# A change to a kernel

A Trainium2 kernel in Tile. Each change is traced through the code before it is run; then its result is given, and at the end why.

## The inputs

From the reference program:

~~~python
D_MODEL = 2048
BATCH = 1
SEQ = 256
DEPTH = 2
N_MIXERS = 2
NORM_EPS = 1e-6
SSD_EXPAND = 2
SSD_D_INNER = SSD_EXPAND * D_MODEL
SSD_HEAD_DIM = 64
SSD_N_HEADS = SSD_D_INNER // SSD_HEAD_DIM
SSD_N_GROUPS = 8
SSD_HEADS_PER_GROUP = SSD_N_HEADS // SSD_N_GROUPS
SSD_D_STATE = 128
SSD_CONV_WIDTH = 4
SSD_CHUNK = 128
SSD_CONV_DIM = SSD_D_INNER + 2 * SSD_N_GROUPS * SSD_D_STATE
SSD_IN_DIM = SSD_D_INNER + SSD_CONV_DIM + SSD_N_HEADS
DA_N_HEADS = 16
DA_HEAD_DIM = D_MODEL // DA_N_HEADS // 2
DA_V_DIM = 2 * DA_HEAD_DIM
Q_BLOCK = 128
D_FF = -(-8 * D_MODEL // (3 * 256)) * 256
kernel_name = "hybrid_ssd_diffattn_sandwich"
_drawn_inputs = setup_inputs
def setup_inputs(seed: int = 0) -> dict:
    key = jax.random.key(seed)
    ks = jax.random.split(key, 24)
    n_ssd = (DEPTH + 1) // 2
    n_att = DEPTH // 2
    f32 = jnp.float32
    def nrm(k, shape, scale):
        return jax.random.normal(k, shape, f32) * scale
    def gain(k, shape):
        return 1.0 + 0.02 * jax.random.normal(k, shape, f32)
    dt = jnp.exp(jax.random.uniform(ks[12], (n_ssd, SSD_N_HEADS), f32)
                 * (math.log(0.1) - math.log(0.001)) + math.log(0.001))
    return {
        "x": jax.random.normal(ks[0], (BATCH, SEQ, D_MODEL), f32),
        "norm_mix_pre": gain(ks[1], (DEPTH, D_MODEL)),
        "norm_mix_post": gain(ks[2], (DEPTH, D_MODEL)),
        "norm_ffn_pre": gain(ks[3], (DEPTH, D_MODEL)),
        "norm_ffn_post": gain(ks[4], (DEPTH, D_MODEL)),
        "ffn_w_gate": nrm(ks[5], (DEPTH, D_MODEL, D_FF), D_MODEL ** -0.5),
        "ffn_w_up": nrm(ks[6], (DEPTH, D_MODEL, D_FF), D_MODEL ** -0.5),
        "ffn_w_down": nrm(ks[7], (DEPTH, D_FF, D_MODEL), D_FF ** -0.5),
        "ssd_w_in": nrm(ks[8], (n_ssd, D_MODEL, SSD_IN_DIM), D_MODEL ** -0.5),
        "ssd_conv_w": nrm(ks[9], (n_ssd, SSD_CONV_WIDTH, SSD_CONV_DIM), SSD_CONV_WIDTH ** -0.5),
        "ssd_conv_b": nrm(ks[10], (n_ssd, SSD_CONV_DIM), 0.02),
        "ssd_dt_bias": dt + jnp.log(-jnp.expm1(-dt)),
        "ssd_a_log": jnp.log(jax.random.uniform(ks[11], (n_ssd, SSD_N_HEADS), f32, 1.0, 16.0)),
        "ssd_d": gain(ks[13], (n_ssd, SSD_N_HEADS)),
        "ssd_norm": gain(ks[14], (n_ssd, SSD_D_INNER)),
        "ssd_w_out": nrm(ks[15], (n_ssd, SSD_D_INNER, D_MODEL), SSD_D_INNER ** -0.5),
        "da_w_qkv": nrm(ks[16], (n_att, D_MODEL, 3 * D_MODEL), D_MODEL ** -0.5),
        "da_lambda_q1": nrm(ks[17], (n_att, DA_HEAD_DIM), 0.1),
        "da_lambda_k1": nrm(ks[18], (n_att, DA_HEAD_DIM), 0.1),
        "da_lambda_q2": nrm(ks[19], (n_att, DA_HEAD_DIM), 0.1),
        "da_lambda_k2": nrm(ks[20], (n_att, DA_HEAD_DIM), 0.1),
        "da_subln": gain(ks[21], (n_att, DA_V_DIM)),
        "da_w_out": nrm(ks[22], (n_att, D_MODEL, D_MODEL), D_MODEL ** -0.5),
    }
def setup_inputs(seed=0):
    import zlib
    import numpy as np
    out = dict(_drawn_inputs(seed))
    spreads = {}
    factors = {'norm_ffn_post': 3.293,
     'ssd_d': 10.078,
     'da_lambda_k1': 11.421,
     'da_lambda_q2': 4.13,
     'da_lambda_k2': 6.134,
     'da_subln': 40.672}
    for name, (base, spread) in spreads.items():
        noise = np.random.default_rng([zlib.crc32(name.encode()), seed]).standard_normal(out[name].shape)
        drawn = base * np.exp(spread * noise) if base else spread * noise
        out[name] = __import__('jax').numpy.asarray(drawn.astype(out[name].dtype))
    for name, factor in factors.items():
        out[name] = (out[name] * factor).astype(out[name].dtype)
    return out
~~~

## The kernel

This version passes the check below. Parts that the changes do not touch are left out, as marked.

~~~python
import math
from collections import deque
from contextlib import ExitStack
import concourse.bass as bass
import concourse.tile as tile
from concourse import mybir
from concourse._compat import with_exitstack
from concourse.masks import make_causal_mask, make_identity, make_upper_triangular
F32 = mybir.dt.float32
F32R = mybir.dt.float32r
AF = mybir.ActivationFunctionType
ALU = mybir.AluOpType
AX = mybir.AxisListType
P = 128
S = 256
NT = 2
D = 2048
KD = D // P
DI = 4096
NH = 64
FF = 5632
NFC = FF // 512
EPS = 1e-6
LAMBDA_INIT = 0.8 - 0.6 * math.exp(-0.3)
NEG = -1e30
WARM = 15
LAG = 4
LAG2 = 2
SEVEN = (2, 4, 6)
SEVEN_G = (2, 3, 4, 6)
SEVEN_F = (3, 2, 4, 6)
PARTS = [((10, 0, 1), (20, 0, 21, 1, 2, 3), {0: (21, 2), 2: (0, 21, 2)}),
# ... lines 33 to 35 left out
def trunk_kernel(ctx, tc, x_rows, x_cols, vec_cols, vec64, post_rows, lam_rows,
# ... lines 37 to 39 left out
    PSUM = bass.MemoryType.PSUM
    const = ctx.enter_context(tc.tile_pool(name="const", bufs=1))
    small = ctx.enter_context(tc.tile_pool(name="small", bufs=2))
    gapp = ctx.enter_context(tc.tile_pool(name="gapp", bufs=1))
    gap1 = gapp.tile([P, 8], F32, name="gap1")
    nc.gpsimd.memset(gap1, 0.0)
    mpool = ctx.enter_context(tc.tile_pool(name="mpool", bufs=2))
    actp = ctx.enter_context(tc.tile_pool(name="actp", bufs=8))
    rawp = ctx.enter_context(tc.tile_pool(name="rawp", bufs=3))
    ssd_ctx = ExitStack()
    hlA = ssd_ctx.enter_context(tc.tile_pool(name="hlA", bufs=4))
    accp = ctx.enter_context(tc.tile_pool(name="accp", bufs=4, space=PSUM))
    auxp = ctx.enter_context(tc.tile_pool(name="auxp", bufs=4, space=PSUM))
    dramp = ctx.enter_context(tc.tile_pool(name="dramp", bufs=1, space=bass.MemoryType.DRAM))
    def aux(name):
        return auxp.tile([P, 512], F32, tag="aux", name=name)
    ident = const.tile([P, P], F32, name="ident")
    make_identity(nc, ident)
    cols = const.tile([P, vec_cols.shape[1]], F32, name="cols")
    nc.scalar.dma_start(cols, vec_cols)
    o = 0
    def take(n):
        nonlocal o
        o += n
        return cols[:, o - n:o]
# ... lines 65 to 70 left out
    mhalf = const.tile([P, 1], F32, name="mhalf")
    nc.vector.memset(mhalf, -0.5)
    table = const.tile([P, 1], F32, name="table")
    nc.scalar.activation(table, mhalf, AF.Exp)
    def rstd_of(ss, n, name, eps=EPS):
        w = ss.shape[1]
        ms = small.tile([P, w], F32, tag=f"ms{w}", name=f"ms_{name}", bufs=4)
        nc.vector.tensor_scalar(ms, ss, 1.0 / n, eps, op0=ALU.mult, op1=ALU.add)
        r = small.tile([P, w], F32, tag=f"rs{w}", name=f"rs_{name}", bufs=6)
        e = mhalf if w == 1 else mhalf.to_broadcast([P, w])
        nc.gpsimd.tensor_tensor(r, ms, e, op=ALU.pow)
        return r
    gap0 = const.tile([P, 88], F32, name="gap0")
    nc.gpsimd.memset(gap0, 0.0)
    xT = [const.tile([P, 4, 2, S], F32R, name=f"xT{n}") for n in range(4)]
    xT_hi, xT_lo = [x[:, :, 0] for x in xT], [x[:, :, 1] for x in xT]
    def x_stat(kt, t):
        sl = slice(t * P, (t + 1) * P)
        return xT_hi[kt // 4][:, kt % 4, sl], xT_lo[kt // 4][:, kt % 4, sl]
# ... lines 90 to 93 left out
    def raw_tile():
        deep[1] += 1
        if deep[0] and deep[1] % 5 in (1, 3):
            return mpool.tile([P, 4, 512], F32, tag="m", name="rawm")
        return rawp.tile([P, 4, 512], F32, tag="raw", name="raw")
    def load(src):
        raw = rawp.tile([P, 4, 512], F32, tag="raw", name="raw")
        nc.sync.dma_start(raw, src)
        return raw
    fine = [1]
    def prep(raw, scale=None):
# ... lines 105 to 107 left out
        hi = hl[0].tile([P, w, 512], F32R, tag="hi", name=f"hi{i}")
        lo = hl[0].tile([P, w, 512], F32R, tag="lo", name=f"lo{i}")
# ... lines 110 to 121 left out
    def halves(src, scale=None, raw=None):
        raw = load(src) if raw is None else raw
        w = hl[1]
        for e in range(0, 4, w):
            hi, lo = prep(raw[:, e:e + w], scale and scale[e:e + w])
            for k in range(0, w, 2):
                yield hi[:, k:k + 2], lo[:, k:k + 2]
    deferred = []
    step_no = [0]
    def later(k, fn):
        at = step_no[0] + k
        i = len(deferred)
        while i and deferred[i - 1][0] > at:
            i -= 1
        deferred.insert(i, (at, fn))
    def tick():
        step_no[0] += 1
        while deferred and deferred[0][0] <= step_no[0]:
            deferred.pop(0)[1]()
    def lookup(dct, key):
        while key not in dct:
            deferred.pop(0)[1]()
        return dct[key]
    def flush(keep=0):
        while len(pending) > keep:
            pending.popleft()()
    def mv(blocks, stat, evac, lag, scale=None, loaded=(), cut=False):
        acc = {}
        last = 2 * len(blocks) - 1
        def run(i, t, hi, lo):
            if i == 0:
                acc[t] = accp.tile([P, 512], F32, tag="acc", name="acc")
            end = cut and i == last and t == 1
            if end:
                evac(t, acc[t])
            for cs in (slice(0, 256), slice(256, 512)) if end else (slice(0, 512),):
                if end:
                    acc[t] = accp.tile([P, 512], F32, tag="acc", name="acc")
                for j in range(2):
                    xh, xl = stat(i, j, t)
                    for q, (a, b) in enumerate(((xh, hi), (xh, lo), (xl, hi))):
                        nc.tensor.matmul(acc[t][:, cs], a, b[:, j, cs],
                                         start=((i == 0 or end) and j == 0 and q == 0),
                                         stop=(i == last - (cut and t == 1 and not end) and j == 1 and q == 2))
                if end:
                    evac(t, acc[t], cs)
            if i == last and not end:
                evac(t, acc[t])
        for b, src in enumerate(blocks):
            raw = loaded[b] if b < len(loaded) else None
            sc = scale(2 * b) + scale(2 * b + 1) if scale else None
            for i, (hi, lo) in enumerate(halves(src, sc, raw), 2 * b):
                run(i, 0, hi, lo)
                pending.append(lambda i=i, hi=hi, lo=lo: run(i, 1, hi, lo))
                flush(lag)
                tick()
    def mvs(jobs, order, stat, lag):
        acc = {}
        def run(job, i, t, hi, lo):
            blocks, evac = jobs[job]
            last = 2 * len(blocks) - 1
            if i == 0:
                acc[job, t] = accp.tile([P, 512], F32, tag="acc", name="acc")
            for j in range(2):
                xh, xl = stat(i, j, t)
                for q, (a, b) in enumerate(((xh, hi), (xh, lo), (xl, hi))):
                    nc.tensor.matmul(acc[job, t], a, b[:, j], start=(i == 0 and j == 0 and q == 0),
                                     stop=(i == last and j == 1 and q == 2))
            if i == last:
                evac(t, acc[job, t])
        for job, b in order:
            for i, (hi, lo) in enumerate(halves(jobs[job][0][b]), 2 * b):
                run(job, i, 0, hi, lo)
                pending.append(lambda job=job, i=i, hi=hi, lo=lo: run(job, i, 1, hi, lo))
                flush(lag)
                tick()
    def ws(blocks, evac):
        flush()
        acc = [accp.tile([P, 512], F32, tag="acc", name="acc") for _ in range(4)]
        last = 2 * len(blocks) - 1
        for i, (hi, lo) in enumerate(h for src in blocks for h in halves(src)):
            for ct in range(4):
                cs = slice(ct * P, (ct + 1) * P)
                for j in range(2):
                    kt = i * 2 + j
                    x = xT[kt // 4][:, kt % 4]
                    nc.tensor.matmul(acc[ct], hi[:, j, cs], x.rearrange("p a s -> p (a s)"),
                                     start=(i == 0 and j == 0), stop=False)
                    nc.tensor.matmul(acc[ct][:, :S], lo[:, j, cs], x[:, 0], start=False,
                                     stop=(i == last and j == 1))
                if i == last:
                    evac(ct, acc[ct][:, :S], acc[ct][:, S:])
            tick()
    def pair(blocks, stat, seven, form, done):
        flush()
        acc = {}
        end = len(blocks) - 1
        def mm(k, st, hi, lo, last):
            first = k not in acc
            if first:
                acc[k] = (auxp.tile([P, 512], F32, tag="aux", name="cp") if isinstance(k, str) else
                          accp.tile([P, 512], F32, tag="acc", name="acc"))
            for q, (a, b) in enumerate(((st[0], hi), (st[0], lo), (st[1], hi))):
                nc.tensor.matmul(acc[k], a, b, start=first and q == 0, stop=last and q == 2)
        ss = {}
        for kp, src in enumerate(blocks):
# ... lines 228 to 232 left out
            if kp not in seven:
                hi, lo = prep(raw)
                for t in range(NT):
                    for c, e in ((0, 2), (1, 0)):
                        for j in range(2):
                            mm((t, c), stat(kp, j, t), hi[:, e + j], lo[:, e + j], kp == end and j == 1)
                        if kp == end:
                            done(t, c, acc[(t, c)], ss)
                    tick()
                continue
            last = kp == seven[-1]
            hi, lo = prep(raw[:, 1:4])
            sh = hl[0].tile([P, 4, 512], F32R, tag="hi", name=f"sh{seq[0]}")
            sl = hl[0].tile([P, 4, 512], F32R, tag="lo", name=f"sl{seq[0]}")
            nc.vector.tensor_tensor(raw[:, 2], raw[:, 2], raw[:, 0], op=ALU.add)
            nc.scalar.copy(sh[:, 0], raw[:, 0])
            nc.scalar.copy(sh[:, 2], raw[:, 2])
            nc.vector.tensor_tensor(raw[:, 1], raw[:, 2], raw[:, 1], op=ALU.subtract)
            nc.scalar.copy(sh[:, 1], raw[:, 1])
            nc.vector.tensor_tensor(raw[:, 3], raw[:, 3], raw[:, 2], op=ALU.add)
            nc.scalar.copy(sh[:, 3], raw[:, 3])
            nc.vector.tensor_tensor(sl[:, 0:3], raw[:, 0:3], sh[:, 0:3].bitcast(F32), op=ALU.subtract)
            nc.vector.tensor_tensor(sl[:, 3], raw[:, 3], sh[:, 3].bitcast(F32), op=ALU.subtract)
            mm("p1", stat(kp, 0, 0), hi[:, 1], lo[:, 1], last)
            mm((0, 0), stat(kp, 1, 0), hi[:, 2], lo[:, 2], False)
            mm((0, 1), form(kp, 3), hi[:, 0], lo[:, 0], False)
            tick()
            mm("p6", form(kp, 2), sh[:, 2], sl[:, 2], last)
            mm("p5", form(kp, 1), sh[:, 1], sl[:, 1], last)
            mm("p7", form(kp, 0), sh[:, 0], sl[:, 0], last)
            mm((1, 0), stat(kp, 1, 1), sh[:, 3], sl[:, 3], False)
            tick()
            if last:
                s1, u, w, x = (t512(n) for n in ("s1", "su", "sw", "sx"))
                nc.scalar.copy(s1, acc["p1"])
                nc.vector.tensor_tensor(u, acc["p6"], s1, op=ALU.subtract)
                nc.vector.tensor_tensor(w, acc["p5"], u, op=ALU.add)
                nc.vector.tensor_tensor(u, acc["p7"], u, op=ALU.add)
                nc.vector.tensor_tensor(x, acc["p7"], w, op=ALU.add)
                ss.update({(0, 0): (s1, ALU.add), (0, 1): (w, ALU.add), (1, 0): (u, ALU.subtract), (1, 1): (x, ALU.add)})
    def split(dst_hi, dst_lo, src):
        nc.scalar.copy(dst_hi, src)
        nc.vector.tensor_tensor(dst_lo, src, dst_hi.bitcast(F32), op=ALU.subtract)
    def act_piece(src, name, scale=None):
        pt = aux(f"pt_{name}").rearrange("p (a b) -> p a b", a=4)
        for j in range(4):
            nc.tensor.transpose(pt[:, j], src[:, j * P:(j + 1) * P], ident)
        hi = actp.tile([P, 4, P], F32R, tag="acth", name=f"ah_{name}")
        lo = actp.tile([P, 4, P], F32R, tag="actl", name=f"al_{name}")
        if scale is None:
            split(hi, lo, pt)
        else:
            nc.scalar.activation(hi, pt, AF.Copy, scale=scale)
            nc.vector.scalar_tensor_tensor(lo, pt, scale, hi.bitcast(F32), op0=ALU.mult, op1=ALU.subtract)
        return hi, lo
    def row_sumsq(dst, src, junk):
        nc.scalar.activation(junk, src, AF.Square, accum_out=dst)
    def make_rstd_bc(dst, rs, diag):
        dgs = [diag() for _ in range(NT)]
        for t in range(NT):
            nc.gpsimd.tensor_scalar(dgs[t], ident, rs[t], None, op0=ALU.mult)
        def spread():
            pb = aux("pb")
            for t in range(NT):
                nc.tensor.matmul(pb[:, t * P:(t + 1) * P], ones, dgs[t], start=True, stop=True)
            nc.vector.tensor_copy(dst, pb[:, :S])
        return spread
    ones = const.tile([P, P], F32, name="ones")
    nc.gpsimd.memset(ones, 1.0)
    rstd_bc = const.tile([P, S], F32, name="rstd_bc")
    s4 = ssd_ctx.enter_context(tc.tile_pool(name="s4", bufs=5))
    s2 = ssd_ctx.enter_context(tc.tile_pool(name="s2", bufs=8))
    s1 = ssd_ctx.enter_context(tc.tile_pool(name="s1", bufs=2))
    pw_ = aux("pwarm")
    for _ in range(WARM):
        nc.tensor.matmul(pw_[:, :P], ones, ones, start=True, stop=True)
    z0_raw, xcs, xc_tiles = [], [], []
    for k2 in range(KD // 2):
        if k2 % 4 == 0:
            xc4 = mpool.tile([P, 4, 2, S], F32, tag="m", name="xc")
            xc_tiles.append(xc4)
        xcs.append(xc4[:, k2 % 4])
        nc.sync.dma_start(xcs[k2], x_cols[:, 2 * k2:2 * k2 + 2])
        if k2 < 6:
            if k2 % 2 == 0:
                z0_raw.append(rawp.tile([P, 4, 512], F32, tag="raw", name="raw"))
            ks = slice(k2 % 2 * 2, k2 % 2 * 2 + 2)
            nc.sync.dma_start(z0_raw[-1][:, ks], w_zxbc[0, k2 // 2][:, ks])
    x_made = set()
    def x_first(kt):
        if kt in x_made:
            return
        x_made.add(kt)
        xc = xcs[kt // 2][:, kt % 2]
        sc = pre_cols[0][:, kt:kt + 1]
        h = xT_hi[kt // 4][:, kt % 4]
        nc.scalar.activation(h, xc, AF.Copy, scale=sc)
        nc.vector.scalar_tensor_tensor(xT_lo[kt // 4][:, kt % 4], xc, sc, h.bitcast(F32),
                                       op0=ALU.mult, op1=ALU.subtract)
    def x_first_stat(i, j, t):
        x_first(2 * i + j)
        return x_stat(2 * i + j, t)
    dts = {}
    def dt_load():
        dts["raw"] = rawp.tile([P, KD, NH], F32, tag="raw", name="dtraw")
        nc.sync.dma_start(dts["raw"], w_dt)
    def dt_split():
        dts["w"] = []
        for e in range(2):
            w = hlA.tile([P, KD // 2, 2 * NH], F32R, tag=("hi", "lo")[e], name=f"dtw{e}")
            split(w[:, :, :NH], w[:, :, NH:], dts["raw"][:, e * KD // 2:(e + 1) * KD // 2])
            dts["w"].append(w)
    def dt_product():
        pdt = dts["p"] = accp.tile([P, 512], F32, tag="acc", name="pdt")
        for kt in range(KD):
            nc.tensor.matmul(pdt, dts["w"][kt // 8][:, kt % 8], xT[kt // 4][:, kt % 4].rearrange("p a s -> p (a s)"),
                             start=kt == 0, stop=kt == KD - 1)
    rs0, rh0 = [], []
    def squares(e):
        q = xc_tiles[e].rearrange("p a e s -> p (a e s)")
        for k in (0, 1024):
            nc.scalar.activation(q[:, k:k + 1024], q[:, k:k + 1024], AF.Square)
        for w in (1024, 512):
            nc.vector.tensor_tensor(q[:, :w], q[:, :w], q[:, w:2 * w], op=ALU.add)
        return q
    def row_stats():
        for kt in range(KD):
            x_first(kt)
        qa, qb = sq[0], squares(1)
        nc.vector.tensor_tensor(qa[:, :512], qa[:, :512], qb[:, :512], op=ALU.add)
        nc.vector.tensor_tensor(qa[:, :S], qa[:, :S], qa[:, S:2 * S], op=ALU.add)
        pss = aux("pss")
        for t in range(NT):
            nc.tensor.matmul(pss[:, t:t + 1], qa[:, t * P:(t + 1) * P], ones[:, :1], start=True, stop=True)
        for t in range(NT):
            rs0.append(rstd_of(pss[:, t:t + 1], D, f"in{t}"))
            r = const.tile([P, 1], F32, name=f"rh0_{t}")
            nc.vector.tensor_scalar(r, rs0[t], 0.5, None, op0=ALU.mult)
            rh0.append(r)
    sq = []
    cwh = s1.tile([P, 48, 4], F32, tag="cwh", name="cwh", bufs=1)
    cbh = s1.tile([P, 48], F32, tag="cbh", name="cbh", bufs=1)
    def halve():
        nc.vector.tensor_scalar(cwh, conv_w, 0.5, None, op0=ALU.mult)
        nc.vector.tensor_scalar(cbh, conv_b, 0.5, None, op0=ALU.mult)
    tri = s1.tile([P, P], F32, tag="tri", name="tri", bufs=1)
    make_upper_triangular(nc, tri, 1.0, diag=True)
    v64 = s1.tile([NH, 2], F32, tag="v64", name="v64", bufs=1)
    nc.scalar.dma_start(v64, vec64)
    def ht(tag, name):
        return s1.tile([NH, S], F32, tag=tag, name=name, bufs=1)
    dt_tok = s1.tile([P, 2, NH], F32, tag="dt_tok", name="dt_tok", bufs=1)
    ac_tok = s1.tile([P, 2, NH], F32, tag="ac_tok", name="ac_tok", bufs=1)
    ex_tok = s1.tile([P, 2, NH], F32, tag="ex_tok", name="ex_tok", bufs=1)
    acum_d = dramp.tile([NH, S], F32, name="acum_d")
    dtr, ta, tb, tcx = ht("dtr", "dtr"), ht("ta", "ta"), ht("tb", "tb"), ht("tc", "tcx")
    def dt_chain():
        p = dts["p"]
        nc.scalar.copy(ta, p[NH:, :S])
        nc.scalar.copy(dtr, p[:NH, S:])
        nc.vector.tensor_tensor(dtr, dtr, p[:NH, :S], op=ALU.add)
        nc.vector.tensor_tensor(dtr, dtr, ta, op=ALU.add)
        nc.vector.tensor_tensor(dtr, dtr, rstd_bc[:NH], op=ALU.mult)
        nc.vector.tensor_scalar(dtr, dtr, v64[:, 0:1], None, op0=ALU.add)
        nc.vector.scalar_tensor_tensor(ta, dtr, -1.0, dtr, op0=ALU.mult, op1=ALU.max)
        nc.scalar.activation(ta, ta, AF.Exp, scale=-1.0)
        nc.vector.tensor_scalar(tb, ta, 2.0, None, op0=ALU.add)
        nc.vector.reciprocal(tb, tb)
        nc.vector.tensor_tensor(ta, ta, tb, op=ALU.mult)
        nc.vector.tensor_tensor(tb, ta, ta, op=ALU.mult)
        nc.vector.tensor_scalar(tcx, tb, 1.0 / 17, 1.0 / 15, op0=ALU.mult, op1=ALU.add)
        for k in (13, 11, 9, 7, 5, 3, 1):
            nc.vector.tensor_tensor(tcx, tcx, tb, op=ALU.mult)
            nc.vector.tensor_scalar(tcx, tcx, 1.0 / k, None, op0=ALU.add)
        nc.vector.tensor_tensor(tcx, tcx, ta, op=ALU.mult)
        nc.vector.tensor_scalar(dtr, dtr, 0.0, None, op0=ALU.max)
        nc.vector.scalar_tensor_tensor(dtr, tcx, 2.0, dtr, op0=ALU.mult, op1=ALU.add)
        aexp = s1.tile([NH, 1], F32, tag="aexp", name="aexp", bufs=1)
        nc.scalar.activation(aexp, v64[:, 1:2], AF.Exp)
        nc.vector.tensor_scalar(ta, dtr, aexp, -1.0, op0=ALU.mult, op1=ALU.mult)
        onesh = s1.tile([NH, P], F32, tag="onesh", name="onesh", bufs=1)
        nc.gpsimd.memset(onesh, 1.0)
        for c in range(2):
            cs = slice(c * P, (c + 1) * P)
            nc.vector.tensor_tensor_scan(tb[:, cs], onesh, ta[:, cs], 0.0, op0=ALU.mult, op1=ALU.add)
        nc.scalar.activation(tcx[:, :P], tb[:, :P], AF.Exp, scale=-1.0, bias=tb[:, P - 1:P])
        nc.scalar.activation(tcx[:, P:], tb[:, P:], AF.Exp)
        nc.sync.dma_start(acum_d, tb)
    def dt_token():
        pq = aux("pdt_tok")
        for k, (src, dst) in enumerate(((dtr, dt_tok), (tb, ac_tok), (tcx, ex_tok))):
            for c in range(2):
                sl = slice((k * 2 + c) * NH, (k * 2 + c + 1) * NH)
                nc.tensor.transpose(pq[:, sl], src[:, c * P:(c + 1) * P], ident[:NH, :NH])
        for k, dst in enumerate((dt_tok, ac_tok, ex_tok)):
            nc.vector.tensor_copy(dst, pq[:, k * 2 * NH:(k + 1) * 2 * NH].rearrange("p (c h) -> p c h", c=2))
    def conv_silu(ps, ch, dst):
        v = s1.tile([P, S], F32, tag="v", name="v", bufs=2)
        nc.scalar.activation(v, ps, AF.Identity, scale=cwh[:, ch, 3:4], bias=cbh[:, ch:ch + 1])
        for k in range(3):
            nc.vector.scalar_tensor_tensor(v[:, 3 - k:], ps[:, :S - 3 + k], cwh[:, ch, k:k + 1], v[:, 3 - k:],
                                           op0=ALU.mult, op1=ALU.add)
        th = s1.tile([P, S], F32, tag="th", name="th", bufs=2)
        nc.scalar.activation(th, v, AF.Tanh)
        nc.vector.scalar_tensor_tensor(dst, th, 1.0, v, op0=ALU.add, op1=ALU.mult)
    def conv_chunk(blocks, ch0, dst, then=None):
        xs, lows = {}, {}
        def conv():
            for ct in range(4):
                x = xs[ct]
                nc.vector.tensor_tensor(x, x, lows[ct], op=ALU.add)
                nc.vector.tensor_tensor(x, x, rstd_bc, op=ALU.mult)
                conv_silu(x, ch0 + ct, x)
        def evac(ct, ps, pl):
            if ct % 2 == 0:
                tk = s1.tile([P, 2, S], F32, tag="tk", name="tk")
                lows.update({ct + e: tk[:, e] for e in range(2)})
            xs[ct] = dst(ct)
            nc.scalar.copy(xs[ct], ps)
            nc.scalar.copy(lows[ct], pl)
            if ct == 3:
                later(1, conv)
                if then:
                    then()
        ws(blocks, evac)
    bT, cT = {}, {}
    def bc_chunk(which, half):
        def dst(ct):
            g = half * 4 + ct
            d = (bT, cT)[which][g] = s1.tile([P, S], F32, tag="bc", name="bc", bufs=8)
            return d
        conv_chunk([w_zxbc[16 + 2 * which + half, k] for k in range(4)], 32 + 8 * which + 4 * half, dst)
    ssd_act = {}
    def decay_load(g, c):
        mt = s4.tile([P, 8, P], F32, tag="s4", name="mt")
        nc.sync.dma_start(mt, acum_d[g * 8:g * 8 + 8, c * P:(c + 1) * P].partition_broadcast(P))
        return mt
    def decay(g, c, mt, cbm):
        for h in range(8):
            nc.scalar.activation(mt[:, h], mt[:, h], AF.Relu, scale=-1.0,
                                 bias=ac_tok[:, c, g * 8 + h:g * 8 + h + 1])
        nc.scalar.activation(mt, mt, AF.Exp, scale=-1.0)
        nc.vector.tensor_tensor(mt, mt, cbm[:, c].unsqueeze(1).to_broadcast([P, 8, P]), op=ALU.mult)
    def products_cb(g, st):
        pcb = aux("pcb")[:, :3 * P].rearrange("p (k q) -> p k q", k=3)
        nc.tensor.matmul(pcb[:, 0:2], bT[g][:, :P], cT[g], start=True, stop=True)
        nc.tensor.matmul(pcb[:, 2], bT[g][:, P:], cT[g][:, P:], start=True, stop=True)
        st["cbm"] = s1.tile([P, 2, P], F32, tag="cbm", name="cbm", bufs=1)
        nc.vector.tensor_tensor(st["cbm"], pcb[:, 0:3:2], tri.unsqueeze(1).to_broadcast([P, 2, P]), op=ALU.mult)
        st["cb"] = s1.tile([P, P], F32, tag="dg", name="cbx")
        nc.scalar.copy(st["cb"], pcb[:, 1])
    zs, ys, gated = {}, {}, {}
    def z_chunk(g, stat=lambda i, j, t: x_stat(2 * i + j, t), loaded=()):
        def z_evac(t, ps):
            z = zs[(t, g)] = s2.tile([P, 512], F32, tag="zs", name="zs", bufs=2)
            th = s2.tile([P, 512], F32, tag="t2", name="zth")
            nc.scalar.activation(th, ps, AF.Tanh, scale=rh0[t])
            nc.vector.scalar_tensor_tensor(z, th, 1.0, ps, op0=ALU.add, op1=ALU.mult)
            gate_group(g, t)
        mv([w_zxbc[g, k] for k in range(4)], stat, z_evac, 1, loaded=loaded)
    def x_chunk(g):
        st, mts = {}, {}
        def dst(ct):
            if ct == 0:
                st["x"] = s4.tile([P, 4, S], F32, tag="s4", name="xg")
            return st["x"][:, ct]
        later(4, lambda: mts.update({c: decay_load(g, c) for c in range(2)}))
        later(6, lambda: products_cb(g, st))
        for c in range(2):
            later(6 + c, lambda c=c: decay(g, c, mts[c], st["cbm"]))
        conv_chunk([w_zxbc[8 + g, k] for k in range(4)], g * 4, dst, lambda: scan_group(g, st, mts))
    def scan_group(g, st, mts):
        h8 = slice(g * 8, g * 8 + 8)
        xd = {}
        def tokens(c):
            xg = st["x"]
            px = aux("px")
            for j in range(4):
                nc.tensor.transpose(px[:, j * P:(j + 1) * P], xg[:, j, c * P:(c + 1) * P], ident)
            px3 = px.rearrange("p (h d) -> p h d", h=8)
            xdt = xd[c] = s2.tile([P, 8, 64], F32, tag="t2", name="xdt")
            nc.vector.tensor_tensor(xdt, px3, dt_tok[:, c, h8].unsqueeze(2).to_broadcast([P, 8, 64]), op=ALU.mult)
        def exb(c):
            return ex_tok[:, c, h8].unsqueeze(2).to_broadcast([P, 8, 64])
        def diag(c):
            py = st[("py", c)] = aux("py").rearrange("p (a l) -> p a l", a=4)
            for a in range(4):
                for e in range(2):
                    nc.tensor.matmul(py[e * 64:(e + 1) * 64, a], xd[c][:, 2 * a + e], mts[c][:, 2 * a + e],
                                     start=True, stop=True)
        def skip(c):
            xg, py = st["x"], st[("py", c)]
            yT = st[("yT", c)] = s2.tile([P, 4, P], F32, tag="t2", name="yT")
            for a in range(4):
                nc.vector.scalar_tensor_tensor(yT[:, a], xg[:, a, c * P:(c + 1) * P], dsk[:, g * 4 + a:g * 4 + a + 1],
                                               py[:, a], op0=ALU.mult, op1=ALU.add)
        def turn(c):
            pt = aux("pyt")
            for a in range(4):
                nc.tensor.transpose(pt[:, a * P:(a + 1) * P], st[("yT", c)][:, a], ident)
            y = s2.tile([P, 8, 64], F32, tag="t2", name="y")
            pt3 = pt.rearrange("p (h d) -> p h d", h=8)
            if c == 0:
                nc.scalar.copy(y, pt3)
            else:
                nc.vector.tensor_tensor(y, st["o"], pt3, op=ALU.add)
            ys[(c, g)] = y
            gate_group(g, c)
        def carry():
            nc.gpsimd.tensor_tensor(xd[0], xd[0], exb(0), op=ALU.mult)
        def off():
            pyo = aux("pyo")
            nc.tensor.matmul(pyo, st["cb"], xd[0].rearrange("p h d -> p (h d)"), start=True, stop=True)
            yo = st["o"] = s2.tile([P, 8, 64], F32, tag="t2", name="yo")
            nc.vector.tensor_tensor(yo, pyo.rearrange("p (h d) -> p h d", h=8), exb(1), op=ALU.mult)
        later(6, lambda: (tokens(0), tokens(1)))
        later(7, lambda: (diag(0), diag(1), skip(0), carry()))
        later(8, lambda: skip(1))
        later(10, lambda: (off(), turn(0), turn(1)))
    def gate_group(g, t):
        if (t, g) not in zs or (t, g) not in ys:
# ... lines 554 to 557 left out
        ss = small.tile([P, 1], F32, tag="ss1", name="ssg", bufs=3)
# ... lines 559 to 562 left out
        if t == NT - 1:
            later(5, lambda: ssd_act.update({(u, g): act_piece(gated[(u, g)], f"s{g}_{u}") for u in range(NT)}))
    m = {}
    def m_tile(t):
        mt = mpool.tile([P, 4, 512], F32, tag="m", name="m")
        for n in range(4):
            m[(t, n)] = mt[:, n]
        return mt
    xres, xr_of = {}, {}
    rstd = {}
    def norm_chain(t, ss4, last_mw, step, final, t512):
        rn = rstd_of(ss4[:, 3:4], D, f"post{step}_{t}", ss4[:, 0:1])
        for n in range(4):
# ... lines 576 to 582 left out
            if final:
                continue
            pt = aux("ptx")
            for j in range(4):
                nc.tensor.transpose(pt[:, j * P:(j + 1) * P], xt[:, j * P:(j + 1) * P], ident)
# ... lines 588 to 594 left out
        def stats():
            st = small.tile([P, 4], F32, tag="ss4", name="ss_x", bufs=3)
            for n in range(4):
                row_sumsq(st[:, n:n + 1], xres[(t, n)], t512("junk"))
            s1_ = small.tile([P, 1], F32, tag="ss1", name="ssx", bufs=3)
            nc.vector.tensor_reduce(s1_, st, axis=AX.X, op=ALU.add)
            rstd[(step, t)] = rstd_of(s1_, D, f"pre{step}_{t}")
        if not final:
            later(5, stats)
    def out_proj(w, first, last, acts, kgs, step, final, lag, t512, pw, scale=None, ns=range(4), two={}, forms=None, md=None, mid=None,
                 weave=False):
        def sums(t, n):
            mt = m[(t, n)]
            row_sumsq(ss4[t][:, n:n + 1], mt, t512("junk"))
            dst = t512("mw") if n == 3 else mt
            (nc.vector if n == 3 else nc.gpsimd).tensor_tensor(dst, mt, pw(n), op=ALU.mult)
            return dst
        up = sorted(kgs)
        def stat(kg, j, t):
            hi, lo = lookup(acts, (t, kg // 2))
            return hi[:, kg % 2 * 2 + j], lo[:, kg % 2 * 2 + j]
        def up_stat(i, j, t):
            return stat(up[i], j, t)
        def row(t, e):
            if t not in ss4:
                ss4[t] = small.tile([P, 4], F32, tag="ss4", name="ss_m", bufs=3)
            if e not in summed[t]:
                summed[t].add(e)
                return sums(t, e)
        ss4 = {}
        summed = {t: set() for t in range(NT)}
        if last:
            pw(0)
            if two:
                pw(1)
        for n, seven in two.items():
            def done(t, c, ps, ss, n=n):
                y, op = ss[(t, c)]
                k = (t, n + 1 - c)
                nc.vector.tensor_tensor(y, ps, y, op=op)
                dst = None if last else md[t][:, (n + 1 - c) * 512:(n + 2 - c) * 512]
                if last:
                    nc.vector.tensor_tensor(m[k], m[k], y, op=ALU.add)
                elif first:
                    nc.sync.dma_start(dst, y)
                else:
                    nc.gpsimd.dma_start(dst, y, accum_op=ALU.add)
            pair([[w[n + e, kg // 2][:, kg % 2 * 2:kg % 2 * 2 + 2] for e in range(2)] for kg in kgs],
                 lambda i, j, t: stat(kgs[i], j, t), [kgs.index(kg) for kg in seven], lambda i, f: form_of(lookup(forms, kgs[i]), f), done)
            if last:
                for e in (0, 1):
                    later(4 + e, lambda e=n + e: [row(t, e) for t in range(NT)])
        if mid:
            mid()
        woven = []
        for n in ns:
            if last:
                if n == 2 and 0 not in ns:
                    later(6, lambda: pw(2))
                else:
                    pw(n)
            def halfway(t, ps, cs):
                mt = m[(t, 3)]
                nc.vector.tensor_tensor(mt[:, cs], mt[:, cs], ps[:, cs], op=ALU.add)
                if cs.start == 0:
                    last_mw.append(t512("mw"))
                    sa = small.tile([P, 1], F32, tag="ss1", name="ssh", bufs=3)
                else:
                    sa = ss4[t][:, 3:4]
                row_sumsq(sa, mt[:, cs], t512("junk")[:, cs])
                if cs.start == 0:
                    nc.vector.scalar_tensor_tensor(ss4[t][:, 0:1], sa, 1.0 / D, ss4[t][:, 0:1], op0=ALU.mult, op1=ALU.add)
                nc.vector.tensor_tensor(last_mw[0][:, cs], mt[:, cs], pw(3)[:, cs], op=ALU.mult)
                if cs.start:
                    norm_chain(t, ss4[t], last_mw[0], step, final, t512)
            last_mw = []
            def evac(t, ps, cs=None, n=n):
                if cs is not None:
                    return halfway(t, ps, cs)
                if final and n == 3 and t == 1:
                    nc.vector.tensor_tensor(m[(t, n)], m[(t, n)], ps, op=ALU.add)
                    return
                if first:
                    if n == 0:
                        m_tile(t)
                    nc.scalar.copy(m[(t, n)], ps)
                else:
                    nc.vector.tensor_tensor(m[(t, n)], m[(t, n)], ps, op=ALU.add)
                if not last:
                    return
                for e in range(n):
                    row(t, e)
                dst = row(t, n)
                if n == 2:
                    p3 = small.tile([P, 1], F32, tag="ss1", name="p3", bufs=3)
                    nc.vector.tensor_reduce(p3, ss4[t][:, 0:3], axis=AX.X, op=ALU.add)
                    nc.vector.tensor_scalar(ss4[t][:, 0:1], p3, 1.0 / D, EPS, op0=ALU.mult, op1=ALU.add)
                if n == 3:
                    norm_chain(t, ss4[t], dst, step, final, t512)
            if weave and n < 2:
                woven.append(([w[n, kg // 2] for kg in up[::2]], evac))
                if n:
                    mvs(woven, [(0, 0), (0, 1), (0, 2), (1, 0), (1, 1), (1, 2), (0, 3), (1, 3)], up_stat, lag)
                continue
            mv([w[n, kg // 2] for kg in up[::2]], up_stat, evac, LAG if last and n == 3 else lag,
               (lambda i: [scale[:, 2 * up[i] + j:2 * up[i] + j + 1] for j in range(2)]) if scale is not None else None,
               cut=final and n == 3)
    for half in range(2):
        if half == 0:
            later(2, dt_load)
            later(5, dt_split)
            later(6, lambda: sq.append(squares(0)))
            later(7, halve)
            later(7, row_stats)
            later(8, dt_product)
            later(8, lambda: later(1, make_rstd_bc(rstd_bc, rs0, lambda: s1.tile([P, P], F32, tag="dg", name="dg"))))
            later(10, dt_chain)
            later(15, dt_token)
            z_chunk(0, x_first_stat, z0_raw)
        bc_chunk(0, half)
        bc_chunk(1, half)
        for g in range(half * 4, half * 4 + 4, 2):
            x_chunk(g)
            x_chunk(g + 1)
            if g > 0:
                z_chunk(g)
            z_chunk(g + 1)
        if half == 0:
            out_proj(w_so, True, False, ssd_act, list(range(8)), 0, False, 1, None, None, ssd_norm)
    out_proj(w_so, False, False, ssd_act, list(range(8, 16)), 0, False, 1, None, None, ssd_norm, ns=range(0, 1))
    flush()
    ssd_ctx.close()
    postp = ctx.enter_context(tc.tile_pool(name="postp", bufs=1))
    t5 = ctx.enter_context(tc.tile_pool(name="t5", bufs=8))
    hlB = ctx.enter_context(tc.tile_pool(name="hlB", bufs=4))
    def t512(name, shape=(P, 512)):
        return t5.tile(list(shape), F32, tag="t512", name=name)
    def load_post(ix):
        def get(n):
            if n not in w:
                w[n] = t512("wpost") if n % 2 else postp.tile([P, 512], F32, tag="post", name="wpost")
                nc.sync.dma_start(w[n], post_rows[ix, n * 512:(n + 1) * 512].partition_broadcast(P))
            return w[n]
        w = {}
        return get
    def xr_tile(name, shape=(P, 2, 512), dtype=F32):
        return postp.tile(list(shape), dtype, tag="xr", name=name, bufs=4)
    def make_form(dct, key, sums, t512, keep=None):
        xf = t512("xf", (P, 2, NT, P))
        f = t512("f", (P, 4, P))
        sums(key, xf)
        b = xf.rearrange("p j t q -> p (j t) q")
        nc.vector.tensor_tensor(f[:, 0:2], xf[:, 0, 1:2].to_broadcast([P, 2, P]), b[:, 0:4:3], op=ALU.subtract)
        nc.vector.tensor_tensor(f[:, 2], xf[:, 0, 0], f[:, 1], op=ALU.subtract)
        nc.vector.tensor_tensor(f[:, 3], xf[:, 1, 0], f[:, 2], op=ALU.subtract)
        ff = dct[key] = xr_tile("ff", (P, 4, 2, P), F32R)
        split(ff[:, :, 0], ff[:, :, 1], f)
        if keep:
            nc.sync.dma_start(keep, ff.rearrange("p f h q -> p (f h q)").bitcast(F32))
    def form_of(ff, f):
        return ff[:, f, 0], ff[:, f, 1]
    def fetch_x(src):
        for t in range(NT):
            for h in range(2):
                xt = xr_tile("x")
                nc.sync.dma_start(xt, src(t, h))
                xr_of[(t, h)] = xt
                for e in range(2):
                    xres[(t, 2 * h + e)] = xt[:, e]
    fetch_x(lambda t, h: x_rows[t, :, h * 1024:(h + 1) * 1024].rearrange("p (e k) -> p e k", e=2))
    hl[:] = [hlB, 4]
    out_proj(w_so, False, True, ssd_act, list(range(8, 16)), 0, False, LAG2, t512, load_post(0), ssd_norm, ns=range(1, 4))
    def u_stat(i, j, t):
        return x_stat(2 * i + j, t)
    xr_d = [[dramp.tile([P, 1024], F32, name=f"xr_d{t}{h}") for h in range(2)] for t in range(NT)]
    def ffn(wg, wu, wd, step, final):
        acts, gt, forms, keep, dforms = {}, {}, {}, {}, {}
        def rs(t):
            return lookup(rstd, (step - 1, t))
        def g_evac(t, ps):
            gt[(t, 10)] = t512("g")
            nc.scalar.activation(gt[(t, 10)], ps, AF.Silu, scale=rs(t))
        def u_evac(t, ps):
            g = gt[(t, 10)]
            nc.vector.scalar_tensor_tensor(g, ps, rs(t), g, op0=ALU.mult, op1=ALU.mult)
            acts[(t, 10)] = act_piece(g, f"f{step}_10_{t}")
        def kp_stat(kp, j, t):
            return x_stat(2 * kp + j, t)
        def kg_stat(kg, j, t):
            hi, lo = lookup(acts, (t, kg // 2))
            return hi[:, kg % 2 * 2 + j], lo[:, kg % 2 * 2 + j]
        def kp_sums(kp, xf):
            x = xT[kp // 2][:, kp % 2 * 2:kp % 2 * 2 + 2].bitcast(F32)
            nc.vector.tensor_tensor(xf.rearrange("p j t q -> p j (t q)"), x[:, :, 0], x[:, :, 1], op=ALU.add)
        def kg_sums(kg, xf):
            for t in range(NT):
                hi, lo = (a[:, kg % 2 * 2:kg % 2 * 2 + 2].bitcast(F32) for a in lookup(acts, (t, kg // 2)))
                nc.vector.tensor_tensor(xf[:, :, t], hi, lo, op=ALU.add)
        def form(kp, f):
            return form_of(lookup(forms, kp), f)
        def g_done(p):
            def done(t, c, ps, ss):
                g, op = ss[(t, c)]
                gt[(t, 2 * p + 1 - c)] = g
                nc.vector.tensor_tensor(g, ps, g, op=op)
                nc.scalar.activation(g, g, AF.Silu, scale=rs(t))
            return done
        def u_done(p):
            def done(t, c, ps, ss):
                ch = 2 * p + 1 - c
                g = gt[(t, ch)]
                y, op = ss[(t, c)]
                nc.vector.tensor_tensor(y, ps, y, op=op)
                nc.vector.scalar_tensor_tensor(g, y, rs(t), g, op0=ALU.mult, op1=ALU.mult)
                def piece():
                    acts[(t, ch)] = act_piece(g, f"f{step}_{ch}_{t}")
                later(3, piece)
            return done
        def twos(w, c):
            return [[w[c + e, kp // 2, :, kp % 2 * 2:kp % 2 * 2 + 2] for e in range(2)] for kp in range(8)]
# ... lines 815 to 819 left out
        for k, kp in enumerate(SEVEN_F):
            keep[kp] = dramp.tile([P, 8 * P], F32, name=f"form{step}_{kp}")
            later(1 + 3 * k, lambda kp=kp: make_form(forms, kp, kp_sums, t512, keep[kp]))
        mv([wu[10, k] for k in range(4)], u_stat, u_evac, LAG2)
        def form_later(k, kg):
            later(k, lambda: make_form(dforms, kg, kg_sums, t512))
        md = [dramp.tile([P, D], F32, name=f"md{step}_{t}") for t in range(NT)]
        deep[0] = True
        for pi, (part, kgs, two) in enumerate(PARTS):
            if pi:
                def reload(kp):
                    forms[kp] = xr_tile("ff", (P, 4, 2, P), F32R)
                    nc.gpsimd.dma_start(forms[kp].rearrange("p f h q -> p (f h q)"), keep[kp])
                forms.clear()
                for k, kp in zip((0, 0, 1, 5), SEVEN_F):
                    if k:
                        later(k, lambda kp=kp: reload(kp))
                    else:
                        reload(kp)
# ... lines 839 to 854 left out
            else:
                deep[0] = False
                later(4, lambda: [nc.sync.dma_start(m_tile(t).rearrange("p n c -> p (n c)"), md[t])
                                  for t in range(NT)])
                out_proj(wd, False, True, acts, kgs, step, final, LAG2, t512, load_post(step), ns=range(2, 4),
                         two=two, forms=dforms,
                         mid=lambda: fetch_x(lambda t, h: xr_d[t][h].rearrange("p (e k) -> p e k", e=2)))
    ffn(w_g0, w_u0, w_d0, 1, False)
    causal = t512("causal", (P, P))
    make_causal_mask(nc, causal, NEG)
    lsum = const.tile([P, 2], F32, name="lsum")
    neglam = const.tile([P, 1], F32, name="neglam")
    def lam():
        lamv = t512("lamv", (P, 4, 64))
        nc.scalar.dma_start(lamv, lam_rows.partition_broadcast(P))
        for e in range(2):
            nc.vector.tensor_tensor(lamv[:, 2 * e], lamv[:, 2 * e], lamv[:, 2 * e + 1], op=ALU.mult)
            nc.vector.tensor_reduce(lsum[:, e:e + 1], lamv[:, 2 * e], axis=AX.X, op=ALU.add)
        nc.scalar.activation(lsum, lsum, AF.Exp)
        nc.vector.tensor_tensor(neglam, lsum[:, 1:2], lsum[:, 0:1], op=ALU.subtract)
        nc.vector.tensor_scalar(neglam, neglam, -LAMBDA_INIT, None, op0=ALU.add)
    later(14, lam)
    subc = const.tile([P, 1], F32, name="subc")
# ... lines 878 to 880 left out
    def attention_group(hg):
        v = {}
        def v_evac(t, ps):
            if t == 0:
                vt = mpool.tile([P, 4, 512], F32, tag="m", name="v")
                v.update({e: vt[:, e] for e in range(NT)})
            nc.scalar.activation(v[t], ps, AF.Copy, scale=lookup(rstd, (1, t)))
        mv([w_qkv[8 + hg, k] for k in range(4)], u_stat, v_evac, LAG2 if hg else LAG)
        flush()
        if hg == 0:
            make_rstd_bc(rstd_bc, [lookup(rstd, (1, t)) for t in range(NT)], lambda: t512("dg", (P, P)))()
            for t in range(NT):
                qsc.append(const.tile([P, 1], F32, name=f"qsc{t}"))
                nc.vector.tensor_scalar(qsc[t], rstd[(1, t)], 0.125, None, op0=ALU.mult)
        qk = {}
        def qk_evac(which, ct, ps, pl):
            if ct % 2 == 0:
                qk[(which, ct // 2)] = actp.tile([P, 2, S], F32, tag=("acth", "actl")[which], name="qk")
            dst = qk[(which, ct // 2)][:, ct % 2]
            nc.scalar.copy(dst, pl)
            nc.vector.tensor_tensor(dst, dst, ps, op=ALU.add)
            if which:
                nc.vector.tensor_tensor(dst, dst, rstd_bc, op=ALU.mult)
        for which in range(2):
            ws([w_qkv[4 * which + hg, k] for k in range(4)],
               lambda ct, ps, pl, which=which: qk_evac(which, ct, ps, pl))
        prT, es, eps_s = {}, {}, {}
        def scores(t, hps):
            nk, ts, nh = t + 1, slice(t * P, (t + 1) * P), 2 * len(hps)
            banks = [aux(f"sc{c}") if t else accp.tile([P, 512], F32, tag="acc", name=f"sc{c}") for c in range(2)]
            sc = [b[:, :nh * nk * P].rearrange("p (h k) -> p h k", h=nh) for b in banks]
            for h in range(nh):
                qT, kT = qk[(0, hps[h // 2])], qk[(1, hps[h // 2])]
                for c in range(2):
                    cp = slice(c * 64, (c + 1) * 64)
                    nc.tensor.matmul(sc[c][:, h], qT[cp, h % 2, ts], kT[cp, h % 2, :nk * P], start=True, stop=True)
            return t, hps, sc
        def softmax(t, hps, sc):
            nk, ts, nh = t + 1, slice(t * P, (t + 1) * P), 2 * len(hps)
            mx = small.tile([P, 2, 4], F32, tag="mx", name="mx", bufs=4)[:, :, :nh]
            sm = small.tile([P, 2, 4], F32, tag="sm", name="sm", bufs=4)[:, :, :nh]
# ... lines 922 to 931 left out
            rs = small.tile([P, 4], F32, tag="rsm", name="rsm", bufs=4)[:, :nh]
# ... lines 933 to 937 left out
            if t not in eps_s:
                eps_s[t] = small.tile([P, 4], F32, tag="eps", name="eps", bufs=4)
# ... lines 940 to 943 left out
        def turn(t, hps):
            nk, nh = t + 1, 2 * len(hps)
            pp = aux("pp").rearrange("p (h b q) -> p h b q", h=nh, b=nk)
            for h in range(nh):
                for kb in range(nk):
                    nc.tensor.transpose(pp[:, h, kb], es[(t, hps[h // 2])][:, h % 2, kb * P:(kb + 1) * P], ident)
            pr = t512("prT", (P, nh, nk, P))
            nc.scalar.copy(pr, pp)
            for k, hp in enumerate(hps):
                prT[(t, hp)] = pr[:, 2 * k:2 * k + 2]
        def weigh(t):
            po = aux("po")
            for hh in range(4):
                hs = slice(hh * P, (hh + 1) * P)
# ... lines 958 to 963 left out
            ss = small.tile([P, 4], F32, tag="sso", name="sso", bufs=2)
            nc.vector.tensor_reduce(ss, ob, axis=AX.X, op=ALU.add)
            nc.vector.scalar_tensor_tensor(ss, ss, 1.0 / P, eps_s[t], op0=ALU.mult, op1=ALU.add)
            ro = small.tile([P, 4], F32, tag="rs4", name="ro", bufs=6)
# ... lines 968 to 970 left out
        def piece(t):
            att[(t, hg)] = act_piece(es[t].rearrange("p h d -> p (h d)"), f"o{hg}_{t}", scale=subc)
        def all_scores():
            b = scores(1, (0,))
            a = scores(0, (0, 1))
            c = scores(1, (1,))
            for x in (a, b, c):
                softmax(*x)
        k = hg < 3
        later(2 + k, all_scores)
        later(9 + k, lambda: (turn(0, (0, 1)), turn(1, (0,)), turn(1, (1,))))
        later(10 + k, lambda: (weigh(0), weigh(1)))
        later(12 + k, lambda: (piece(0), piece(1)))
    for hg in range(4):
        attention_group(hg)
# ... lines 986 to 988 left out
def _pack(w):
    k, n = w.shape
    return w.reshape(k // 512, 4, P, n // 512, 512).transpose(3, 0, 2, 1, 4)
def _cols(v):
    v = v.reshape(v.shape[0] // P, P, -1).transpose(1, 0, 2)
    return v.reshape(P, -1)
# ... lines 995 to 1019 left out
def kernel(**inputs):
# ... lines 1021 to 1027 left out
    for name, v in _layout(_np, {k: _np.asarray(v) for k, v in inputs.items()}).items():
        v = _np.ascontiguousarray(v)
        arrays[f"in_{name}_dram"] = v
        args.append(nc.dram_tensor(f"in_{name}_dram", v.shape, _mybir.dt.from_np(v.dtype), kind="ExternalInput").ap())
    args.append(nc.dram_tensor("out_0_dram", (S, D), _mybir.dt.float32, kind="ExternalOutput").ap())
# ... lines 1033 to 1037 left out
~~~

## The check

Each version is built for the chip and then run in the instruction-level simulator with its race detector on. The run must end, and the outputs must be finite and agree with the reference within bounds. A version can fail by a data race, a semaphore race, a deadlock, NaN or inf, wrong values, a read of memory that it has not written, or a refusal by the build. The simulator fills memory that was never written with NaN and refuses most reads of bytes that still belong to an earlier tile. Tile gives a tile its slot at its first write; tiles of one tag take their slots in the order in which the code first writes them, while other ready work may be reordered; a deadlock over slots is found when the kernel is built.

## Change 1, to the kernel above

~~~diff
--- before.py
+++ after.py
@@ -343,7 +343,7 @@
             split(w[:, :, :NH], w[:, :, NH:], dts["raw"][:, e * KD // 2:(e + 1) * KD // 2])
             dts["w"].append(w)
     def dt_product():
-        pdt = dts["p"] = accp.tile([P, 512], F32, tag="acc", name="pdt")
+        pdt = dts["p"] = aux("pdt")
         for kt in range(KD):
             nc.tensor.matmul(pdt, dts["w"][kt // 8][:, kt % 8], xT[kt // 4][:, kt % 4].rearrange("p a s -> p (a s)"),
                              start=kt == 0, stop=kt == KD - 1)
@@ -705,8 +705,7 @@
             later(5, dt_split)
             later(6, lambda: sq.append(squares(0)))
             later(7, halve)
-            later(7, row_stats)
-            later(8, dt_product)
+            later(7, lambda: (dt_product(), row_stats()))
             later(8, lambda: later(1, make_rstd_bc(rstd_bc, rs0, lambda: s1.tile([P, P], F32, tag="dg", name="dg"))))
             later(10, dt_chain)
             later(15, dt_token)
~~~

### Trace

1. The diff, hunk by hunk.
   - Hunk 1: `pdt` changes from a tile of `accp`, tag `acc`, to `aux("pdt")`, a tile of `auxp`, tag `aux`. Both are `[P, 512]` F32, one bank, with `bufs=4`.
   - Hunk 2: `later(7, row_stats)` and `later(8, dt_product)` become one entry at step 7 that calls `dt_product()` and then `row_stats()`. The buffers touched include `dts["w"]`, `xT`, `xc_tiles`, `pdt` and `pss`.

2. Hunk 1, space. The pools hold 4 + 4 banks before and after, and PSUM has 8 banks per partition, so nothing grows. The shape [128, 512] F32 is 2048 bytes, exactly one bank. The operand is still a PSUM matmul output, and `dt_chain` reads `p[NH:, :S]` and `p[:NH, S:]` with ScalarE and `p[:NH, :S]` with VectorE, both of which may read PSUM.

3. Hunk 1, slots. Can the `aux` ring lock up? The order of first writes is `pwarm`, `pdt`, `pss`, `pb` (spread, step 9), then later `pdt_tok` (step 15) and so on. `pwarm` has no reader, `pss` is read by `rstd_of`, and `pb` by `tensor_copy`. `pdt` is held until `dt_chain` at step 10, which needs `rstd_bc`, written from `pb`. `pb` takes the fourth slot, so it does not wait on `pdt`. The fifth tile comes after `dt_chain` in the code. No cycle exists here.

4. Hunk 1, accumulation bits. The chain runs `start=kt == 0` to `stop=kt == KD - 1` in its own bank; `pss` and `pb` lie in other banks. The Trainium skill's PSUM page says that `first_mm` clears only the bank × quadrants written, so no other group is disturbed.

5. Hunk 2, timing. `step_no` is 0 when the entries are queued. `z_chunk(0, x_first_stat, z0_raw)` calls `mv` with 4 blocks. `halves` yields two pairs per block whether `hl[1]` is 2 or 4, so `i` runs 0 to 7 with one `tick()` after each. The first trip, `i=0`, ends with step 1; trip `i=4` ends with step 5 (`dt_split`); `i=6` ends with step 7; `i=7` ends with step 8. `later` places equal steps in call order, so at step 7 `halve` runs, then the new lambda.

6. Who has written `xT` at step 7? The only writer in this phase is `x_first(kt)`, reached from `x_first_stat` through `x_first(2 * i + j)`, or from the loop in `row_stats`.
   - Trip `i=0` makes kt 0 and 1, which are `xT[0][:, 0]` and `xT[0][:, 1]`.
   - Trip `i=3` makes kt 6 and 7.
   - Trip `i=6` makes kt 12 and 13, which are `xT[3][:, 0]` and `xT[3][:, 1]`.
   - kt 14 and 15, `xT[3][:, 2]` and `xT[3][:, 3]`, belong to trip `i=7`, not yet traced.
   The pending `run(i, 1, ...)` entries ask only for kt already in `x_made`.

7. What does `dt_product` read at that point? Its loop covers `for kt in range(KD)`, 16 trips. The first reads `xT[0][:, 0]`, a middle one (kt 8) reads `xT[2][:, 0]`, and both are written. The last two read `xT[3][:, 2]` and `xT[3][:, 3]`, hi and lo, 512 columns each. Before the change, `row_stats` ran first and its `for kt in range(KD): x_first(kt)` filled 14 and 15. Now that loop comes after the matmuls in the code.

8. Could scheduling rescue this? Dependencies follow the traced order: the `x_first(14)` writes come after the reads, so they are ordered as write-after-read, behind the matmuls. `xT3` is a `const` tile with `bufs=1` and its own name, and its quarters for kt 14 and 15 are written nowhere earlier in the printed lines. The two quarters therefore hold never-written bytes on every schedule.

9. The other operand: `dts["w"]` has two tiles, both written by `dt_split` at step 5, two steps earlier; kt 14 and 15 use `dts["w"][1][:, 6]` and `[:, 7]`. Those are complete. `row_stats` itself still performs all `x_first` calls before `squares(1)` overwrites the raw columns, so the in-place squaring is harmless.

10. Weighing. The PSUM move holds. The reordering makes the matmuls for kt 14 and 15 read `xT[3]` quarters before any write, with certainty. The simulator's NaN fill would also spread through `pdt` into `dtr` and the scan, but that follows the unwritten read, which is met first. The forecast is a failure by reading never-written memory, with NaN as the neighbouring way of reporting it.

Verdict before the run: it reads memory that it has not written, or goes out of bounds (chance of passing: 3 in 100).

### Result

The version read memory that it had not written, or went out of bounds.

~~~text
RuntimeError: Attempt to read data for sbuf tensor xT3_102 (id: 15) accessed memory that's uninitialized
~~~

## Trying a fix

Steps 6 to 8 found this fault: `xT3` in the message is `xT[3]`, whose quarters for kt 14 and 15 are unwritten. A repair must trace `x_first` before each matmul of `dt_product`; calling it there keeps both the new order and the `aux` tile.

~~~diff
--- before.py
+++ after.py
@@ -346,4 +346,5 @@
         pdt = dts["p"] = aux("pdt")
         for kt in range(KD):
+            x_first(kt)
             nc.tensor.matmul(pdt, dts["w"][kt // 8][:, kt % 8], xT[kt // 4][:, kt % 4].rearrange("p a s -> p (a s)"),
                              start=kt == 0, stop=kt == KD - 1)
~~~

`x_made` skips kt 0 to 13, so only 14 and 15 are written, before their matmuls and before `squares(1)`; the raw columns are already loaded. The later calls become no-ops. The `aux` ring holds `pwarm`, `pdt`, `pss` and `pb` before `dt_chain` frees `pdt`, so four slots suffice. No space is added. The remaining risk is a race fault that the first message hid, which looks small. Chance of passing: 94 in 100.

The patched version passed the check.

The run confirms that the message is gone and that no race or value fault follows it in the simulator; the patched version was not run on a chip. The patch cures the fault. The `x_first` calls for kt 14 and 15 only move ahead of their matmuls, and nothing of the change is given up: the `aux` tile and the product ahead of the row statistics both stay. The printed code shows no second place to mend.

## Why change 1 failed

The rule that decides the case is Tile's: dependencies follow the order in which the code traces reads and writes, so a write traced after a read cannot supply it.

The kernel before the change was protected twice. `row_stats` at step 7 completed the `x_first` loop, and `dt_product` waited for step 8, after trip `i=7`, which would have made kt 14 and 15 if the loop had not.

A chip (not run) would be harmed, because the product would take whatever bytes lay in those slices.

The trace in hindsight. The forecast of the trace was right. Steps 6 and 7 decided it, by counting what had been made at step 7 against what the loop reads; step 8 ruled out a rescue by reordering. The result settles the doubt over whether a left-out line writes those slices. The patched version keeps `aux("pdt")`, so the slot argument of step 3 held when the kernel was built. The NaN spread named in step 10 was not reached in the failing version, and the patched version does not have its source.

To carry over. When a deferred call is moved earlier or swapped with its neighbour, count which slices its full loop reads and which producer calls have been traced by that tick, including producers hidden inside the neighbour.
